# A change to a kernel

A Trainium2 kernel in raw Bass. Each change is traced through the code before it is run; then its result is given, and at the end why.

## The inputs

From the reference program:

~~~python
D_MODEL = 1024
BATCH = 1
SEQ = 256
DEPTH = 2
HEAD_DIM = 64
MOBA_HEADS = 8
MOBA_BLOCK = 256
MOBA_TOPK = 3
SB_HEADS = 8
MLA_HEADS = 8
MLA_Q_LORA = 256
MLA_KV_LORA = 128
MLA_NOPE = 64
MLA_ROPE = 32
MLA_V = 64
MLA_QK = MLA_NOPE + MLA_ROPE
ROPE_THETA = 500000.0
PARTIAL_ROT = HEAD_DIM // 4
Q_BLOCK = 128
D_FF = 2816
N_BRANCH = 3
BRANCH_W = 512
N_SUB = 3
EPS = 1e-6
MOBA_W = MOBA_HEADS * HEAD_DIM
SB_W = SB_HEADS * HEAD_DIM
SPLIT_1 = 3 * MOBA_W
SPLIT_2 = SPLIT_1 + 3 * SB_W
SPLIT_3 = SPLIT_2 + MLA_Q_LORA
SPLIT_4 = SPLIT_3 + MLA_KV_LORA
SPLIT_5 = SPLIT_4 + MLA_ROPE
N_IN = SPLIT_5 + N_BRANCH * D_MODEL
ROPE_THETA_2 = 10000.0
NORM_EPS = 1e-6
BIG = 1e9
NSA_HEADS = 8
NSA_KV_GROUPS = 2
NSA_HEADS_PER_GROUP = NSA_HEADS // NSA_KV_GROUPS
CMP_BLOCK = 32
CMP_STRIDE = 16
CMP_HIDDEN = 256
SLC_BLOCK = 64
SLC_TOPK = 16
WINDOW = 512
NSA_WIDTH = NSA_HEADS * HEAD_DIM
NSA_KV_WIDTH = NSA_KV_GROUPS * HEAD_DIM
DIFF_HEADS = 4
DIFF_QK_WIDTH = DIFF_HEADS * 2 * HEAD_DIM
def setup_inputs(seed=0):
    out = dict(first_inputs(seed))
    for name, value in second_inputs(seed + 1).items():
        if name != "x":
            out[name + "_2"] = value
    return out
def setup_inputs(seed=0):
    import zlib
    import numpy as np
    out = dict(_drawn_inputs(seed))
    spreads = {}
    factors = {'mla_q_norm': 4.281,
     'cmp_pos_k_2': 25.289,
     'cmp_k_w2_2': 2.675,
     'cmp_pos_v_2': 5.178,
     'diff_lq1_2': 4.712,
     'diff_lk1_2': 8.0,
     'diff_lq2_2': 3.483,
     'diff_lk2_2': 8.0,
     'diff_subln_2': 4.208,
     'sgu_norm_2': 8.0,
     'b_merge_2': 8.0,
     'sgu_b_2': 3.443,
     'ffn_norm_2': 2.92}
    for name, (base, spread) in spreads.items():
        noise = np.random.default_rng([zlib.crc32(name.encode()), seed]).standard_normal(out[name].shape)
        drawn = base * np.exp(spread * noise) if base else spread * noise
        out[name] = __import__('jax').numpy.asarray(drawn.astype(out[name].dtype))
    for name, factor in factors.items():
        out[name] = (out[name] * factor).astype(out[name].dtype)
    return out
~~~

## The kernel

This version passes the check below. Parts that the changes do not touch are left out, as marked.

~~~python
import math
from collections import Counter
from contextlib import ExitStack, contextmanager
import numpy as np
import concourse.bass as bass
from concourse import mybir
F32 = mybir.dt.float32
F32R = mybir.dt.float32r
I32 = mybir.dt.int32
ALU = mybir.AluOpType
ACT = mybir.ActivationFunctionType
AX = mybir.AxisListType
P = 128
S = 256
D = 1024
KD = D // P
DEPTH = 2
FF = 2816
HD = 64
HEADS = 8
NJ = FF // 256
TW = 2048
RING = 3
# ... lines 24 to 26 left out
MLA_QK = MLA_NOPE + MLA_ROPE
# ... lines 28 to 96 left out
    "tile_used": 75, "ug_ready": 1, "vq_ready": 1, "vr_ready": 1, "vs_ready": 1, "vsum_ready": 1, "wt_ready":
# ... lines 98 to 113 left out
        for turn, per in self.loops:
# ... lines 115 to 117 left out
    def counts(self, name):
        self.n[name] += 1
        return self.sems[name], UNIT.get(name, 1)
    def next(self, name, k=1):
        self.n[name] += k
        return self.sems[name], self.value(name, self.n[name])
    def nth(self, name, n):
        assert n >= 1, (name, n)
        return self.sems[name], self.value(name, n)
    @contextmanager
    def loop(self, count, per):
        before = Counter(self.n)
# ... lines 130 to 138 left out
def build(nc, w, ada, xin, cin, posin, const_in, block1_in, par1_in, block2_in, norms2_in, final_in, out):
    ctx = ExitStack()
    with ctx:
# ... lines 142 to 144 left out
        whi = sb("whi", [RING, TW], F32R)
        wlo = sb("wlo", [RING, TW], F32R)
        x = sb("x", [2, D])
        hx = sb("hx", [2, KD, S], F32R)
        hhi, hlo = hx[:, 0, :, :], hx[:, 1, :, :]
        yhi = sb("yhi", [2, 4, S], F32R)
# ... lines 151 to 157 left out
        set_a = sb("set_a", [20, S])
        set_b = sb("set_b", [12, S])
        bufA = sb("bufA", [2, 384])
        bufB = sb("bufB", [2, 384])
# ... lines 162 to 181 left out
        rsum = sb("rsum", [2, 2])
# ... lines 183 to 190 left out
        ps = ctx.enter_context(nc.psum_tensor("ps", [P, 8, 512], F32))
# ... lines 192 to 194 left out
        def c1(name):
            a, b = BLOCK1[name]
            return blk[:, a:b]
# ... lines 198 to 203 left out
        sq = set_a[:, 0:8, :]
# ... lines 205 to 260 left out
        cq_raw = set_a[:, 12:15, :]
        kr = merged[64:96, 7, :]
        gs = ff[:, :, :]
# ... lines 264 to 281 left out
        od = set_a[:, 8:12, :]
# ... lines 283 to 285 left out
        vg = set_a[:, 4:8, :].rearrange("p (t c) s -> p t (c s)", t=2)
# ... lines 287 to 292 left out
        early = adat[:, :, :].rearrange("p a (c s) -> p (a c) s", s=S)
        late = cact[:, :].rearrange("p (c s) -> p c s", s=S)
        def gates_at(n, half):
            return early[:, 4 * half:4 * half + 4, :] if n == 1 else late if (n, half) == (2, 1) else gs
# ... lines 297 to 303 left out
        class Instance:
            def __init__(self, q, k, units, scale, turns, values, pair_units, rows, double_turn, fused=False,
                         halves=True):
# ... lines 307 to 312 left out
        moba = Instance(q_moba, k_moba, 8, HD ** -0.5, 8, lambda u, kb: head_values(va, u, kb), 2,
                        lambda u: (64 * (u % 2), 64 * (u % 2) + 64), True)
        mla = Instance(q_mla, k_mla, 8, MLA_QK ** -0.5, 8, lambda u, kb: head_values(vm, u, kb), 2,
# ... lines 316 to 318 left out
        nsa = Instance(q_nsa, k_nsa, 16, HD ** -0.5, 16,
                       lambda u, kb: (v_slc, v_win)[nsa_branch(u)][:, kb, 128 + HD * (u // 8):128 + HD * (u // 8) + HD], 4,
                       lambda u: (64 * (u % 2), 64 * (u % 2) + 64), True)
        diff = Instance(q_sb, k_sb, 8, HD ** -0.5, 4, lambda u, kb: vb[:, kb, 128 * u:128 * u + 128], 1,
                        lambda u: (0, 128), False, fused=True)
        @block.sync
        def _(sp):
# ... lines 326 to 348 left out
        def _(pe):
            T = Tally(pe, sems)
            mm = nc.tensor.matmul
            free6 = [None]
            fresh_h = [False]
            def blocks(out_ap, pairs, start=True, stop=True, skip=False):
                last = None
                for i, (sh, sl, mh, ml) in enumerate(pairs):
                    first, end = i == 0, i == len(pairs) - 1
                    mm(out_ap, sh, mh, start=start and first, stop=False, skip_group_check=skip)
                    mm(out_ap, sh, ml, start=False, stop=False, skip_group_check=skip)
                    last = mm(out_ap, sl, mh, start=False, stop=stop and end, skip_group_check=skip)
                return last
            def tile():
                slot = T.n["lo_ready"] % RING
                pe.wait_ge(*T.next("lo_ready"))
                return slot
            def wait_bank6():
                if free6[0]:
                    pe.wait_ge(*T.nth(*free6[0]))
            def open_fill():
                k = T.n["fills"]
                T.n["fills"] += 1
# ... lines 372 to 378 stand in the diff
                        for i in range(chunks):
                            col = k * width + i * P
                            last = blocks(ps[:, bank, i * S:(i + 1) * S],
                                          [(whi[:, slot, col:col + P], wlo[:, slot, col:col + P],
                                            hhi[:, k, :], hlo[:, k, :])],
                                          start=(k == 0 and i == 0), stop=(k == KD - 1), skip=True)
# ... lines 385 to 395 stand in the diff
                                  [(hhi[:, k, t * P:(t + 1) * P], hlo[:, k, t * P:(t + 1) * P],
                                    whi[:, slot, k * S:(k + 1) * S], wlo[:, slot, k * S:(k + 1) * S])
                                   for k in range(KD)])
                return last
            def project(kind):
                slot = tile()
                bank = open_fill()
                last = features(bank, slot) if kind == "features" else tokens(bank, slot)
                last.then_inc(*T.counts("tile_used"))
# ... lines 405 to 436 left out
            def scores(ins, units):
                k = T.n["s_ready"]
                n = len(units)
                if units[0] >= 2:
                    pe.wait_ge(*T.nth("sm_ready", k + n - 2))
                for lo, hi, at in ((0, 128, slice(0, 128)), (128, 256, slice(128, 384))):
                    for i, u in enumerate(units):
                        last = mm(ps[:, (k + i) % 2, at], ins.q(u, lo, hi), ins.k(u, 0, hi), start=True, stop=True)
                        if lo:
                            last.then_inc(*T.counts("s_ready"))
            def turn(ins, u):
                k = T.n["t_ready"]
                pe.wait_ge(*T.next("p_ready"))
                back = 1 if ins.double_turn else 0
                if u > back:
                    pe.wait_ge(*T.nth("pt_ready", k - back))
                bank = 7 if ins.double_turn and u % 2 else 2
                src = bufB[:, 0 if ins.fused else u % 2, :]
                for i in range(3):
                    last = nc.tensor.transpose(ps[:, bank, i * P:(i + 1) * P], src[:, i * P:(i + 1) * P], ident)
                last.then_inc(*T.counts("t_ready"))
# ... lines 458 to 462 left out
            def weigh_whole(ins, u):
                open_pair()
                pe.wait_ge(*T.next("pt_ready"))
                o = ps[:, 3, 0:S]
                pT = bufC[:, u % 2, :]
                mm(o, ins.values(u, 0), pT[:, 0:256], start=True, stop=False, skip_group_check=True)
                mm(o[:, 128:256], ins.values(u, 1), pT[:, 256:384], start=False, stop=True, skip_group_check=True)\
                    .then_inc(*T.counts("o_ready"))
            def weigh(ins, u, ready, before=lambda u: None):
# ... lines 472 to 474 left out
                units = (u, u + 1)
# ... lines 476 to 482 left out
                for i in range(2):
                    mm(o[i], ins.values(units[i], 0), bufC[:, i, 0:256], start=first, stop=False,
                       skip_group_check=True)
                for i in range(2):
# ... lines 487 to 493 stand in the diff
                        elif s % 2 == 0:
                            scores(ins, (s, s + 1))
# ... lines 496 to 508 stand in the diff
            def sticks(beside):
                for s in range(HEADS + 3):
                    if s < HEADS and s % 2 == 0:
# ... lines 512 to 517 left out
                        for i in range(2):
                            mm(ps[:, (k + i) % 2, 256:384], k_sb(s + i, 128, 256), q_sb(s + i, 128, 256),
                               start=True, stop=True).then_inc(*T.counts("z_ready"))
# ... lines 521 to 541 stand in the diff
                if bank == 4:
                    pe.wait_ge(*T.nth("pj_out", T.n["fills"]))
                elif k >= 1:
                    pe.wait_ge(*T.nth("m_free", k))
                for i in range(4):
                    last = blocks(ps[:, bank + i // 2, (i % 2) * S:(i % 2 + 1) * S],
# ... lines 548 to 553 stand in the diff
            def wait_pairs():
                pe.wait_ge(*T.nth("y_ready", T.n["pairs"]))
            def output_projection(gate=None):
# ... lines 557 to 562 left out
                for c_ in range(2):
                    slot = tile()
                    rows(slot, 0, c_, 0)
                    rows(slot, 0, c_, 1).then_inc(*T.counts("tile_used"))
                pe.wait_ge(*T.next("ml_ready"))
                pe.wait_ge(*T.nth("pj_out", T.n["fills"]))
# ... lines 569 to 574 left out
                    rows(slot, 1, c_, 1).then_inc(*T.counts("tile_used"))
# ... lines 576 to 598 left out
                    features_wide(bank, slot).then_inc(*T.counts("tile_used"))
# ... lines 600 to 612 left out
                last.then_inc(*T.counts("tile_used"))
# ... lines 614 to 630 left out
            with T.loop(DEPTH, LAYER1):
# ... lines 632 to 636 left out
                for i in range(4):
                    project("features")
                    if i:
                        pe.wait_ge(*T.nth("pj_out", T.n["fills"] - 1))
                        rotate(c1("perm_moba"), set_a[:, 2 * i - 2:2 * i, :], ps[:, 6, :])
                project("tokens")
                pe.wait_ge(*T.nth("pj_out", T.n["fills"] - 1))
                rotate(c1("perm_moba"), set_a[:, 6:8, :], ps[:, 6, :])
                project("tokens")
# ... lines 646 to 662 stand in the diff
                    if s == 0:
                        slot = tile()
                        bank = open_fill()
                        blocks(ps[0:96, bank, 0:S], [(whi[:, slot, k * 96:(k + 1) * 96],
# ... lines 667 to 672 stand in the diff
                        mm(stat[:, 0, :], c1("inv256"), sq[:, 1, :], start=False, stop=True)
                        mm(stat[:, 1, :], c1("inv128"), sq[:, 2, :], start=True, stop=True)\
# ... lines 675 to 680 left out
                    elif s == 2:
                        slot = tile()
                        wait_h(3)
                        for i in range(4):
# ... lines 685 to 692 left out
                            last.then_inc(*T.counts("tile_used" if i == 3 else "part_ready"))
                        pe.wait_ge(*T.nth("pj_out", T.n["fills"] - 4))
                        rotate(c1("perm_mla")[64:96, 64:128], kr, ps[64:128, 6, 0:S])
                    elif s == 4:
# ... lines 697 to 707 left out
                        for t in range(2):
# ... lines 709 to 711 left out
                            last = blocks(ps[:, bank, :],
                                          [(smallhi[:, 512 + t * P:512 + (t + 1) * P],
# ... lines 714 to 737 stand in the diff
                merge_gate()
# ... lines 739 to 742 left out
            with T.loop(DEPTH, LAYER2) as layer:
# ... lines 744 to 748 left out
                pe.wait_ge(*T.nth("pj_out", T.n["fills"] - 1))
                rotate(c2("perm_half"), set_a[:, 0:2, :], ps[:, 6, :])
                project("features")
                pe.wait_ge(*T.nth("pj_out", T.n["fills"] - 1))
                rotate(c2("perm_half"), set_a[:, 2:4, :], ps[:, 6, :])
                for i in range(2):
                    slot = tile()
                    features(open_fill(), slot, chunks=1).then_inc(*T.counts("part_ready"))
                    tokens(open_fill(), slot).then_inc(*T.counts("tile_used"))
                    pe.wait_ge(*T.nth("pj_out", T.n["fills"] - 1))
                    rotate(c2("perm_half"), set_a[:, 8 + 2 * i:10 + 2 * i, :], ps[:, 6, :])
                slot = tile()
                features(open_fill(), slot, width=128, chunks=1).then_inc(*T.counts("tile_used"))
# ... lines 762 to 779 left out
                        last.then_inc(*T.counts("tile_used"))
# ... lines 781 to 823 left out
                pe.wait_ge(*T.nth("pj_out", T.n["fills"]))
                pe.wait_ge(*T.nth("rope_done", T.n["rot_ready"]))
                def beside_nsa(s):
# ... lines 827 to 829 left out
                    if s in (1, 3):
# ... lines 831 to 837 stand in the diff
                        return None
                    h = nsa_head(u)
                    return lambda o: mm(o, vcm[0:N_CMP, h // 4, :], pcT[:, 2 * h:2 * h + 2, :]
# ... lines 841 to 859 stand in the diff
                    pe.wait_ge(*T.next("sq_ready"))
                    for j in range(2):
# ... lines 862 to 868 stand in the diff
                    for n in range(2):
                        last = mm(ps[:, g // 2, (g % 2) * S + n * P:(g % 2) * S + (n + 1) * P],
# ... lines 871 to 876 stand in the diff
                merge_gate()
# ... lines 878 to 886 left out
        def _(act):
            T = Tally(act, sems)
            A = nc.scalar.activation
            def split_high():
# ... lines 891 to 893 left out
                if k - (RING - 1) >= 1:
                    act.wait_ge(*T.nth("tile_used", k - (RING - 1)))
                A(whi[:, slot, :], raw[:, slot, :], ACT.Copy).then_inc(*T.counts("hi_ready"))
            def split_ahead():
                if T.n["hi_ready"] < T.n["tile_used"] + RING:
                    split_high()
            def tile_done(wait=True):
                split_ahead()
                if wait:
                    act.wait_ge(*T.next("tile_used"))
                else:
                    T.n["tile_used"] += 1
            def taken(rows=P):
                bank = 4 + T.n["pj_out"] % 2
                return ps[0:rows, bank, :]
            def take(dst, scale=1.0, rows=P):
                A(dst, taken(rows).rearrange("p (a s) -> p a s", a=2) if len(dst.shape) == 3 else taken(rows),
                  ACT.Copy, scale=scale).then_inc(*T.counts("pj_out"))
# ... lines 912 to 986 left out
            def pair_taken(dst, n_units):
                T.n["o_ready"] += n_units
                act.wait_ge(*T.nth("o_ready", T.n["o_ready"]))
                A(dst, ps[:, 3, 0:S], ACT.Copy).then_inc(*T.counts("yhi_ready"))
            def exps(ins, u, t0):
                act.wait_ge(*T.next("sm_ready"))
                if u >= 2:
                    act.wait_ge(*T.nth("t_ready", t0 + (u // 2 if ins.fused else u - 1)))
                for i, (a, b) in enumerate(((0, 128), (128, 384))):
                    last = A(bufB[:, u % 2, a:b], bufA[:, u % 2, a:b], ACT.Exp, bias=nmax[:, u % 2, i:i + 1],
                             scale=-1.0, accum_out=esum[:, u % 2, i:i + 1])
                last.then_inc(*T.counts("e_ready"))
            def turned(ins, u, o0):
                act.wait_ge(*T.next("t_ready"))
                if u >= 2:
                    act.wait_ge(*T.nth("o_ready", o0 + u - 1))
                bank = 7 if ins.double_turn and u % 2 else 2
# ... lines 1004 to 1035 stand in the diff
                    if s < HEADS:
                        act.wait_ge(*T.next("zm_ready"))
                        if s >= 2:
                            act.wait_ge(*T.nth("r_ready", r0 + s - 1))
# ... lines 1040 to 1060 left out
            def gate_into(dst, n, half, i, free):
                tile_done()
                act.wait_ge(*T.nth("m_free", T.n["gates"] // 2 + free))
                c0 = n * KD + 4 * half + 2 * i
                bank = taken()
                for j in range(2):
                    last = A(dst[:, 2 * i + j, :], bank[:, j * S:(j + 1) * S], ACT.Tanh, scale=0.5,
                             bias=gate_b[:, c0 + j:c0 + j + 1])
                last.then_inc(*T.counts("pj_out"))
            def merge_step(k, n, half, later=False):
# ... lines 1071 to 1115 left out
                    act.wait_ge(*T.next("tile_used"))
# ... lines 1117 to 1127 left out
                T.n["tile_used"] += 1
# ... lines 1129 to 1145 left out
            with T.loop(DEPTH, LAYER1) as layer:
                sublayer_begin(modf[:, 0, 8:16], modf[:, 0, 0:8])
                with act.If(layer < 1):
                    act.wait_ge(sems["raw_full1"], 16)
                    A(whi[:, 1, :], raw[:, 1, :], ACT.Copy).then_inc(sems["hi_ready"], 1)
# ... lines 1151 to 1154 left out
                    take(set_a[:, 2 * i:2 * i + 2, :])
                for i in range(2):
# ... lines 1157 to 1178 stand in the diff
                        for i in range(3):
                            act.wait_ge(*T.next("t2_ready"))
# ... lines 1181 to 1191 left out
                    elif s == 4:
# ... lines 1193 to 1195 left out
                        act.wait_ge(*T.next("part_ready"))
                        take(vm[:, 0, :])
# ... lines 1198 to 1211 stand in the diff
                sublayer_begin(modf[:, 2, 8:16], modf[:, 2, 0:8])
                ffn(False)
            with T.loop(DEPTH, LAYER2) as layer:
# ... lines 1215 to 1272 left out
                def beside_nsa(s):
                    if s in (1, 3):
                        tile_done()
                        take(vb[:, :, (s // 2) * S:(s // 2 + 1) * S])
# ... lines 1277 to 1295 stand in the diff
                squares(od, 4, None, sq_od)
                act.drain()
# ... lines 1298 to 1306 left out
                A(rsum[:, 0, :], rsum[:, 0, :], ACT.Exp, scale=-0.5).then_inc(*T.counts("vr_ready"))
# ... lines 1308 to 1333 left out
        def _(v):
            T = Tally(v, sems)
            tt, ts, stt = nc.vector.tensor_tensor, nc.vector.tensor_scalar, nc.vector.scalar_tensor_tensor
# ... lines 1337 to 1348 left out
            def tile_done(wait=True):
                if T.n["lo_ready"] < T.n["tile_used"] + RING:
                    split_low()
                if wait:
                    v.wait_ge(*T.next("tile_used"))
                else:
                    T.n["tile_used"] += 1
# ... lines 1356 to 1446 left out
            def masks(ins, u, e0):
                bank = T.n["s_ready"] % 2
                v.wait_ge(*T.next("s_ready"))
                if u >= 2:
                    v.wait_ge(*T.nth("e_ready", e0 + u - 1))
                apart()
                for i, (a, b, m) in enumerate(((0, 128, c("negmask")[:, 128:256]), (128, 384, c("negmask")))):
                    last = nc.vector.tensor_tensor_reduce(bufA[:, u % 2, a:b], ps[:, bank, a:b], m, -ins.scale, 3e38,
                                                          ALU.add, ALU.min, nmax[:, u % 2, i:i + 1])
                last.then_inc(*T.counts("sm_ready"))
            def norms(ins, u, factor):
# ... lines 1458 to 1475 left out
            def pair_low(n, pair):
                v.wait_ge(*T.next("yhi_ready"))
                tt(ylo[:, n % 2, pair, :], ps[:, 3, 0:S],
# ... lines 1479 to 1498 stand in the diff
                    if 2 <= s <= HEADS + 1:
                        u = s - 2
                        v.wait_ge(*T.next("r_ready"))
                        tt(bufA[:, u % 2, :], bufA[:, u % 2, :], ps[:, 2, 0:384], ALU.add)\
                            .then_inc(*T.counts("arg_ready"))
# ... lines 1504 to 1510 left out
                    if 1 <= s <= HEADS:
                        u = s - 1
                        v.wait_ge(*T.next("l_ready"))
                        stt(out=bufB[:, u % 2, :], in0=bufA[:, u % 2, :], scalar=0.0, in1=bufB[:, u % 2, :],
                            op0=ALU.max, op1=ALU.add).then_inc(*T.counts("sp_ready"))
# ... lines 1516 to 1520 left out
            def merge_step(k, n, half, later=False, at=gs, bank=6):
# ... lines 1522 to 1539 left out
            def last_modulation(i):
                ada_unit(modc[:, 2, i:i + 1])
# ... lines 1542 to 1629 left out
                T.n["tile_used"] += 1
# ... lines 1631 to 1676 left out
            with T.loop(DEPTH, LAYER1) as layer:
# ... lines 1678 to 1691 left out
                tile_done(False)
                rope(set_a[:, 6:8, :], set_a[:, 6:8, :], rot6, over(cos1, 2), over(sin1, 2), rstd[:, :, :])
# ... lines 1694 to 1704 stand in the diff
                def beside_sticks(s):
                    if s == 0:
# ... lines 1707 to 1712 stand in the diff
                            stt(out=set_a[:, 4 + i, :], in0=cq_raw[:, i, :], scalar=g, in1=rstd[:, i // 2, :],
# ... lines 1714 to 1739 left out
                    if s < 8:
# ... lines 1741 to 1752 stand in the diff
                ffn(ada_units=2, ada_if=layer < DEPTH - 1, after=lambda: (gate_of(2, 0.5), new_gate()))
# ... lines 1754 to 1756 left out
            with T.loop(DEPTH, LAYER2) as layer:
# ... lines 1758 to 1822 left out
                tt(l30, l30, over(c("cmask01"), HEADS), ALU.mult).then_inc(*T.counts("cp_ready"))
                tile_done(False)
                T.n["pj_out"] += 1
                def beside_nsa(s):
# ... lines 1827 to 1859 stand in the diff
                               in1=yhi[:, 1, i, :].bitcast(F32), op0=ALU.mult, op1=ALU.subtract)
                last.then_inc(*T.counts("ol_ready"))
# ... lines 1862 to 1895 left out
        def _(g):
# ... lines 1897 to 1941 left out
    half = HD // 2
# ... lines 1943 to 2006 left out
    def merge(gates, g0, branch, n_, halves=(0, 1)):
        for half in halves:
# ... lines 2009 to 2027 left out
        last = inp["mix_w_branch"][l, 2]
# ... lines 2029 to 2051 left out
        for half in range(2):
# ... lines 2053 to 2113 left out
~~~

## The check

Each version is built for the chip and then run in the instruction-level simulator with its race detector on. The run must end, and the outputs must be finite and agree with the reference within bounds. A version can fail by a data race, a semaphore race, a deadlock, NaN or inf, wrong values, a read of memory that it has not written, or a refusal by the build. The simulator fills memory that was never written with NaN and refuses most reads of bytes that still belong to an earlier tile.

## Change 1, to the kernel above

~~~diff
--- before.py
+++ after.py
@@ -372,7 +372,7 @@
                 if k >= 2:
                     pe.wait_ge(*T.nth("pj_out", k - 1))
                 return 4 + k % 2
-            def features(bank, slot, width=256, nk=KD, chunks=2):
+            def features(bank, slot, width=256, chunks=2):
                 if fresh_h[0]:
                     for k in range(KD):
                         pe.wait_ge(*T.next("h_ready"))
@@ -385,11 +385,19 @@
                     fresh_h[0] = False
                     return last
                 for i in range(chunks):
-                    last = blocks(ps[:, bank, i * S:(i + 1) * S],
-                                  [(whi[:, slot, k * width + i * P:k * width + (i + 1) * P],
-                                    wlo[:, slot, k * width + i * P:k * width + (i + 1) * P],
-                                    hhi[:, k, :], hlo[:, k, :]) for k in range(nk)])
+                    last = chunk(bank, slot, i, width)
                 return last
+            def chunk(bank, slot, i, width=256):
+                return blocks(ps[:, bank, i * S:(i + 1) * S],
+                              [(whi[:, slot, k * width + i * P:k * width + (i + 1) * P],
+                                wlo[:, slot, k * width + i * P:k * width + (i + 1) * P],
+                                hhi[:, k, :], hlo[:, k, :]) for k in range(KD)])
+            def features_around(between):
+                slot = tile()
+                bank = open_fill()
+                chunk(bank, slot, 0)
+                between()
+                chunk(bank, slot, 1).then_inc(*T.counts("tile_used"))
             def tokens(bank, slot):
                 for t in range(2):
                     last = blocks(ps[:, bank, t * S:(t + 1) * S],
@@ -487,7 +495,7 @@
                     mm(o[i][:, 128:256], ins.values(units[i], 1), bufC[:, i, 256:384], start=False, stop=True,
                        skip_group_check=True).then_inc(*T.counts("o_ready"))
             def attend(ins, beside, before=lambda u: None, first_turn=lambda: None):
-                for s in range(ins.units + (2 if ins.fused else 3)):
+                for s in range(ins.units - 2):
                     if s < ins.units:
                         if not ins.halves:
                             scores(ins, (s,))
@@ -496,13 +504,13 @@
                     if s == 2:
                         first_turn()
                     if not ins.fused:
-                        if 2 <= s <= ins.units + 1:
+                        if s >= 2:
                             turn(ins, s - 2)
                         if s >= 4 and s % 2 == 0:
                             weigh(ins, s - 4, "pt_ready", before)
                     beside(s)
                     if ins.fused:
-                        if 1 <= s <= ins.units and s % 2 == 0:
+                        if s >= 2 and s % 2 == 0:
                             turn(ins, s // 2 - 1)
                         if s >= 3 and s % 2:
                             weigh_whole(ins, s // 2 - 1)
@@ -521,21 +529,22 @@
                     if s >= 4 and s % 2 == 0:
                         weigh(stick, s - 4, "w_ready")
                     beside(s)
-                    if 1 <= s <= HEADS:
-                        u = s - 1
-                        pe.wait_ge(*T.next("sp_ready"))
-                        if u >= 1:
-                            pe.wait_ge(*T.nth("arg_ready", T.n["r_ready"]))
-                        sp_ = bufB[:, u % 2, :]
-                        mm(ps[:, 2, 0:256], c1("neg_lower"), sp_[:, 0:256], start=True, stop=False,
-                           skip_group_check=True)
-                        mm(ps[:, 2, 128:256], c1("neg_ones"), sp_[:, 256:384], start=False, stop=True,
-                           skip_group_check=True)
-                        mm(ps[:, 2, 256:384], c1("neg_lower"), sp_[:, 256:384], start=True, stop=True,
-                           skip_group_check=True).then_inc(*T.counts("r_ready"))
+                    if 1 <= s < HEADS:
+                        sums(s - 1)
+            def sums(u):
+                pe.wait_ge(*T.next("sp_ready"))
+                if u >= 1:
+                    pe.wait_ge(*T.nth("arg_ready", T.n["r_ready"]))
+                sp_ = bufB[:, u % 2, :]
+                mm(ps[:, 2, 0:256], c1("neg_lower"), sp_[:, 0:256], start=True, stop=False,
+                   skip_group_check=True)
+                mm(ps[:, 2, 128:256], c1("neg_ones"), sp_[:, 256:384], start=False, stop=True,
+                   skip_group_check=True)
+                mm(ps[:, 2, 256:384], c1("neg_lower"), sp_[:, 256:384], start=True, stop=True,
+                   skip_group_check=True).then_inc(*T.counts("r_ready"))
             def merge_gate():
                 project("features")
-            def merge_branch(n, bank=6):
+            def merge_branch(n, bank=6, between=lambda: None):
                 slot = tile()
                 k = T.n["merges"]
                 T.n["merges"] += 1
@@ -548,6 +557,8 @@
                                   [(whi[:, slot, kk * 512 + i * P:kk * 512 + (i + 1) * P],
                                     wlo[:, slot, kk * 512 + i * P:kk * 512 + (i + 1) * P],
                                     yhi[:, n % 2, kk, :], ylo[:, n % 2, kk, :]) for kk in range(4)])
+                    if i == 0:
+                        between()
                 last.then_inc(*T.counts("tile_used"))
                 if bank == 6:
                     free6[0] = ("m_free", T.n["merges"])
@@ -646,17 +657,18 @@
                 pe.wait_ge(*T.nth("pj_out", T.n["fills"]))
                 pe.wait_ge(*T.nth("rope_done", T.n["rot_ready"]))
                 def beside_moba(s):
-                    if s < 4:
-                        project("features")
-                    elif s < 6:
-                        project("tokens")
-                    elif s == 6:
-                        project("features")
-                    elif s == 7:
-                        slot = tile()
-                        features(open_fill(), slot, width=128, chunks=1).then_inc(*T.counts("tile_used"))
+                    project("features" if s < 4 else "tokens")
                 attend(moba, beside_moba)
-                pe.wait_ge(*T.nth("pj_out", T.n["fills"]))
+                scores(moba, (6, 7))
+                turn(moba, 4)
+                weigh(moba, 2, "pt_ready")
+                features_around(lambda: turn(moba, 5))
+                slot = tile()
+                features(open_fill(), slot, width=128, chunks=1).then_inc(*T.counts("tile_used"))
+                turn(moba, 6)
+                weigh(moba, 4, "pt_ready")
+                turn(moba, 7)
+                pe.wait_ge(*T.nth("pj_out", T.n["fills"] - 1))
                 def rotate_q(i):
                     rotate(c1("perm_mla")[64:96, 64:128], set_a[64:96, 2 * i:2 * i + 2, :], ps[64:128, 6, :])
                 def beside_sticks(s):
@@ -667,6 +679,7 @@
                                                       wlo[:, slot, k * 96:(k + 1) * 96],
                                                       hhi[:, k, :], hlo[:, k, :]) for k in range(KD)])\
                             .then_inc(*T.counts("tile_used"))
+                        weigh(moba, 6, "pt_ready")
                         wait_bank6()
                         pe.wait_ge(*T.next("sq_ready", 2))
                         mm(stat[:, 0, :], c1("inv256"), sq[:, 0, :], start=True, stop=False)
@@ -714,24 +727,31 @@
                                             smalllo[:, 512 + t * P:512 + (t + 1) * P], wv[0], wv[1])])
                             last.then_inc(*T.counts("tile_used" if t == 1 else "part_ready"))
                             rotate_q(2 + t)
-                    elif s in (5, 8):
-                        if s == 5:
-                            wait_bank6()
+                    elif s == 5:
+                        wait_bank6()
                         merge_branch(0)
+                    elif s == 8:
+                        merge_branch(0, between=lambda: sums(7))
                 sticks(beside_sticks)
-                wait_pairs()
                 pe.wait_ge(*T.nth("pj_out", T.n["fills"]))
                 pe.wait_ge(*T.nth("rope_done", T.n["rot_ready"]))
                 pe.wait_ge(*T.next("kr_ready"))
                 def beside_mla(s):
-                    if s < 6:
-                        if s % 3 == 2:
-                            merge_branch(1)
-                        else:
-                            merge_gate()
-                    elif s in (6, 8):
+                    if s == 2:
+                        wait_pairs()
+                    if s % 3 == 2:
+                        merge_branch(1)
+                    else:
                         merge_gate()
                 attend(mla, beside_mla)
+                scores(mla, (6, 7))
+                turn(mla, 4)
+                weigh(mla, 2, "pt_ready")
+                features_around(lambda: turn(mla, 5))
+                turn(mla, 6)
+                weigh(mla, 4, "pt_ready")
+                features_around(lambda: turn(mla, 7))
+                weigh(mla, 6, "pt_ready")
                 merge_gate()
                 wait_pairs()
                 merge_branch(2)
@@ -831,7 +851,7 @@
                         project("tokens")
                     elif s in (5, 7):
                         project("features")
-                    elif s in (9, 11, 13, 15):
+                    elif s in (9, 11, 13):
                         merge_gate()
                 def compressed(u):
                     if nsa_branch(u):
@@ -841,19 +861,34 @@
                                         .rearrange("p a t -> p (a t)"), start=True, stop=False,
                                         skip_group_check=True)
                 attend(nsa, beside_nsa, compressed, lambda: pe.wait_ge(*T.next("ct_out")))
-                pe.wait_ge(*T.nth("pj_out", T.n["fills"]))
-                wait_pairs()
+                scores(nsa, (14, 15))
+                turn(nsa, 12)
+                weigh(nsa, 10, "pt_ready", compressed)
+                turn(nsa, 13)
+                def behind_13():
+                    turn(nsa, 14)
+                    weigh(nsa, 12, "pt_ready", compressed)
+                features_around(behind_13)
+                turn(nsa, 15)
+                pe.wait_ge(*T.nth("pj_out", T.n["fills"] - 1))
                 pe.wait_ge(*T.nth("rope_done", T.n["rot_ready"]))
                 def beside_diff(s):
                     if s in (0, 2):
                         project("tokens")
-                    elif s in (3, 4, 6, 8):
+                        if s == 0:
+                            weigh(nsa, 14, "pt_ready", compressed)
+                    elif s in (3, 4):
                         merge_gate()
-                    elif s in (5, 9):
-                        if s == 5:
-                            wait_bank6()
+                    elif s == 5:
+                        wait_bank6()
                         merge_branch(0)
                 attend(diff, beside_diff)
+                scores(diff, (6, 7))
+                features_around(lambda: turn(diff, 2))
+                weigh_whole(diff, 2)
+                features_around(lambda: turn(diff, 3))
+                weigh_whole(diff, 3)
+                merge_branch(0)
                 merge_gate()
                 wait_bank6()
                 for i in range(2):
@@ -862,7 +897,6 @@
                         last = mm(ps[:, 6 + i, j * S:(j + 1) * S], c2("inv128"), sq_od[:, 2 * i + j, :],
                                   start=True, stop=True)
                     last.then_inc(*T.counts("stat_ready"))
-                merge_gate()
                 pe.wait_ge(*T.next("vs_ready"))
                 pe.wait_ge(*T.next("wt_ready"))
                 for g in range(4):
@@ -871,6 +905,7 @@
                                   vg[:, n, g * P:(g + 1) * P], c2("sgu_wT")[:, g * P:(g + 1) * P],
                                   start=True, stop=True)
                 last.then_inc(*T.counts("sg_ready"))
+                merge_gate()
                 pe.wait_ge(*T.next("ol_ready"))
                 free6[0] = None
                 merge_branch(1)
@@ -1004,32 +1039,32 @@
                 A(bufC[:, u % 2, :], ps[:, bank, 0:384], ACT.Copy).then_inc(*T.counts("pt_ready"))
             def attend(ins, n, beside):
                 t0, o0 = T.n["t_ready"], T.n["o_ready"]
-                for s in range(ins.units + (2 if ins.fused else 3)):
-                    last = not ins.fused and ins.units - 1 <= s <= ins.units + 1
-                    if last:
-                        turned(ins, s - 2, o0)
+                for s in range(ins.units - 2):
                     split_ahead()
-                    if s < ins.units:
-                        exps(ins, s, t0)
+                    exps(ins, s, t0)
                     if not ins.fused:
-                        if 2 <= s < ins.units - 1:
+                        if s >= 2:
                             turned(ins, s - 2, o0)
                         if s >= 3 and (s - 2) % ins.pair_units == 0:
                             pair_taken(yhi[:, n % 2, (s - 3) // ins.pair_units, :], ins.pair_units)
                     beside(s)
                     if ins.fused:
-                        if 1 <= s <= ins.units and s % 2 == 0:
+                        if s >= 2 and s % 2 == 0:
                             turned(ins, s // 2 - 1, o0)
-            def sticks(n, beside):
-                r0, o0 = T.n["r_ready"], T.n["o_ready"]
+                return t0, o0
+            def sticks(n, beside, earlier=0):
+                r0, o0 = T.n["r_ready"], T.n["o_ready"] + earlier
                 for s in range(HEADS + 3):
-                    split_ahead()
+                    if s < HEADS:
+                        split_ahead()
                     if 2 <= s <= HEADS + 1:
                         u = s - 2
                         act.wait_ge(*T.next("arg_ready"))
                         if u >= 2:
                             act.wait_ge(*T.nth("o_ready", o0 + u - 1))
                         A(bufC[:, u % 2, :], bufA[:, u % 2, :], ACT.Exp).then_inc(*T.counts("w_ready"))
+                    if s >= HEADS:
+                        split_ahead()
                     latent = s in (2, 4)
                     if latent:
                         beside(s)
@@ -1157,22 +1192,28 @@
                     tile_done()
                     take(va[:, :, i * S:(i + 1) * S])
                 def beside_moba(s):
-                    if s >= 8:
-                        return
                     tile_done()
                     if s < 4:
                         take(set_b[:, 2 * s:2 * s + 2, :], scale=HD ** -0.5 if s < 2 else 1.0)
-                    elif s < 6:
+                    else:
                         take(vb[:, :, (s - 4) * S:(s - 3) * S])
-                    elif s == 6:
-                        take(cq_raw[:, 0:2, :])
-                    else:
-                        A(cq_raw[:, 2, :], taken()[:, 0:S], ACT.Copy).then_inc(*T.counts("pj_out"))
-                attend(moba, 0, beside_moba)
+                t0, o0 = attend(moba, 0, beside_moba)
+                exps(moba, 6, t0)
+                turned(moba, 4, o0)
+                pair_taken(yhi[:, 0, 1, :], 2)
+                split_ahead()
+                turned(moba, 5, o0)
+                exps(moba, 7, t0)
+                tile_done()
+                take(cq_raw[:, 0:2, :])
+                tile_done()
+                A(cq_raw[:, 2, :], taken()[:, 0:S], ACT.Copy).then_inc(*T.counts("pj_out"))
+                turned(moba, 6, o0)
+                pair_taken(yhi[:, 0, 2, :], 2)
+                turned(moba, 7, o0)
                 def beside_sticks(s):
                     if s == 0:
-                        A(sq[:, 0:2, :], cq_raw[:, 0:2, :], ACT.Square).then_inc(*T.counts("sq_ready"))
-                        A(sq[:, 2, :], cq_raw[:, 2, :], ACT.Square).then_inc(*T.counts("sq_ready"))
+                        pair_taken(yhi[:, 0, 3, :], 2)
                         root(2)
                         tile_done()
                         A(kr, ps[64:96, 4 + T.n["pj_out"] % 2, 0:S], ACT.Copy).then_inc(*T.counts("pj_out"))
@@ -1198,14 +1239,25 @@
                         tile_done()
                         take(vm[:, 1, :])
                         act.wait_ge(*T.next("kr_ready"))
-                sticks(1, beside_sticks)
-                def beside_mla(s):
-                    if s < 6:
-                        merge_step(s % 3, 1, s // 3)
-                    elif s in (6, 8):
-                        merge_step(s // 8, 2, 0)
+                act.drain()
+                A(sq[:, 0:2, :], cq_raw[:, 0:2, :], ACT.Square).then_inc(*T.counts("sq_ready"))
+                A(sq[:, 2, :], cq_raw[:, 2, :], ACT.Square).then_inc(*T.counts("sq_ready"))
+                sticks(1, beside_sticks, 2)
                 use_exp_tanh()
-                attend(mla, 2, beside_mla)
+                t0, o0 = attend(mla, 2, lambda s: merge_step(s % 3, 1, s // 3))
+                split_ahead()
+                turned(mla, 4, o0)
+                pair_taken(yhi[:, 0, 1, :], 2)
+                exps(mla, 6, t0)
+                turned(mla, 5, o0)
+                exps(mla, 7, t0)
+                merge_step(0, 2, 0)
+                split_ahead()
+                turned(mla, 6, o0)
+                pair_taken(yhi[:, 0, 2, :], 2)
+                turned(mla, 7, o0)
+                merge_step(1, 2, 0)
+                pair_taken(yhi[:, 0, 3, :], 2)
                 last_merge()
                 use_ln_exp()
                 output_projection(False)
@@ -1277,19 +1329,39 @@
                     elif s in (5, 7):
                         tile_done()
                         take(u_act[:, s - 5:s - 3, :])
-                    elif s in (9, 11, 13, 15):
+                    elif s in (9, 11, 13):
                         gate_into(gates_at(1, (s - 9) // 4), 1, (s - 9) // 4, (s - 9) // 2 % 2, 0)
-                attend(nsa, 0, beside_nsa)
+                t0, o0 = attend(nsa, 0, beside_nsa)
+                split_ahead()
+                exps(nsa, 14, t0)
+                turned(nsa, 12, o0)
+                pair_taken(yhi[:, 0, 2, :], 4)
+                turned(nsa, 13, o0)
+                exps(nsa, 15, t0)
+                turned(nsa, 14, o0)
+                gate_into(gates_at(1, 1), 1, 1, 1, 0)
+                turned(nsa, 15, o0)
                 def beside_diff(s):
                     if s in (0, 2):
                         tile_done()
                         take(vg[:, :, s // 2 * S:(s // 2 + 1) * S])
-                    elif s in (3, 4, 6, 8):
-                        half = s // 6
-                        gate_into(gs, 0, half, (3, 4, 6, 8).index(s) % 2, half)
-                    elif s in (5, 9):
+                        if s == 0:
+                            pair_taken(yhi[:, 0, 3, :], 4)
+                    elif s in (3, 4):
+                        gate_into(gs, 0, 0, s - 3, 0)
+                    elif s == 5:
                         tile_done(False)
-                attend(diff, 1, beside_diff)
+                t0, _ = attend(diff, 1, beside_diff)
+                o0 = T.n["o_ready"]
+                split_ahead()
+                turned(diff, 2, o0)
+                exps(diff, 6, t0)
+                exps(diff, 7, t0)
+                gate_into(gs, 0, 1, 0, 1)
+                split_ahead()
+                turned(diff, 3, o0)
+                gate_into(gs, 0, 1, 1, 1)
+                tile_done(False)
                 T.n["o_ready"] += 4
                 A(vg[:, :, :], vg[:, :, :], ACT.Gelu_apprx_tanh)
                 act.wait_ge(*T.next("y_ready", 8))
@@ -1479,20 +1551,24 @@
                    yhi[:, n % 2, pair, :].bitcast(F32), ALU.subtract).then_inc(*T.counts("y_ready"))
             def attend(ins, n, beside, factor=lambda u: None):
                 e0, o0 = T.n["e_ready"], T.n["o_ready"]
-                for s in range(ins.units + (2 if ins.fused else 3)):
-                    if s < ins.units:
-                        masks(ins, s, e0)
-                    if 1 <= s <= ins.units:
+                for s in range(ins.units - 2):
+                    early = ins.halves and s >= 2 and s % 2 == 0
+                    if early:
+                        norms(ins, s - 1, factor(s - 1))
+                    masks(ins, s, e0)
+                    if s >= 1 and not early:
                         norms(ins, s - 1, factor(s - 1))
                     if not ins.fused and s >= 3 and (s - 2) % ins.pair_units == 0:
                         pair_low(n, (s - 3) // ins.pair_units)
                     beside(s)
                     if ins.fused:
                         if s >= 3 and s % 2:
-                            v.wait_ge(*T.nth("o_ready", o0 + s // 2))
-                            nc.vector.tensor_copy(od[:, s // 2 - 1, :], ps[:, 3, 0:S])\
-                                .then_inc(*T.counts("y_ready"))
+                            whole_taken(s // 2 - 1, o0)
                 T.n["o_ready"] += ins.turns
+                return e0, o0
+            def whole_taken(u, o0):
+                v.wait_ge(*T.nth("o_ready", o0 + u + 1))
+                nc.vector.tensor_copy(od[:, u, :], ps[:, 3, 0:S]).then_inc(*T.counts("y_ready"))
             def sticks(n, beside):
                 w0 = T.n["w_ready"]
                 for s in range(HEADS + 3):
@@ -1694,11 +1770,22 @@
                 tile_done(False)
                 T.n["pj_out"] += 6
                 def beside_moba(s):
-                    if s < 8:
-                        tile_done(False)
-                        T.n["pj_out"] += 1
-                        last_modulation(s)
-                attend(moba, 0, beside_moba)
+                    tile_done(False)
+                    T.n["pj_out"] += 1
+                    last_modulation(s)
+                e0, _ = attend(moba, 0, beside_moba)
+                norms(moba, 5, None)
+                masks(moba, 6, e0)
+                masks(moba, 7, e0)
+                pair_low(0, 1)
+                norms(moba, 6, None)
+                tile_done(False)
+                norms(moba, 7, None)
+                last_modulation(6)
+                tile_done(False)
+                last_modulation(7)
+                T.n["pj_out"] += 2
+                pair_low(0, 2)
                 def rope_q(i):
                     q_ = set_a[64:96, 2 * i:2 * i + 2, :]
                     rope(q_, q_, rot6[64:96], over(cosm, 2), over(sinm, 2), rstd[64:96, :, :])
@@ -1707,6 +1794,7 @@
                         tile_done(False)
                         T.n["pj_out"] += 1
                         T.n["sq_ready"] += 2
+                        pair_low(0, 3)
                         root()
                         for i in range(3):
                             g = p1("q_norm", i, 1) if i < 2 else p1("kv_norm")
@@ -1741,12 +1829,21 @@
                         last_modulation(8 + s)
                 sticks(1, beside_sticks)
                 def beside_mla(s):
-                    if s < 6:
-                        merge_step(s % 3, 1, s // 3)
+                    merge_step(s % 3, 1, s // 3)
+                    if s < 5:
                         last_modulation(16 + s)
-                    elif s in (6, 8):
-                        merge_step(s // 8, 2, 0)
-                attend(mla, 2, beside_mla)
+                e0, _ = attend(mla, 2, beside_mla)
+                norms(mla, 5, None)
+                masks(mla, 6, e0)
+                masks(mla, 7, e0)
+                pair_low(2, 1)
+                norms(mla, 6, None)
+                last_modulation(21)
+                merge_step(0, 2, 0)
+                norms(mla, 7, None)
+                pair_low(2, 2)
+                merge_step(1, 2, 0)
+                pair_low(2, 3)
                 last_merge(lambda half: last_modulation(22 + half))
                 output_projection(False, lambda: (gate_of(1, 1.0), new_gate(), shift_scale(2), new_gain()))
                 sublayer_begin()
@@ -1827,33 +1924,52 @@
                     if s in (3, 5, 7, 9):
                         q_ = set_b[:, s - 3:s - 1, :]
                         rope(q_, q_, rot6, over(cos2, 2), over(sin2, 2), rstd[:, :, :])
-                    if s < 16 and s % 2:
+                    if s % 2:
                         tile_done(False)
                         T.n["pj_out"] += 1
                 def branch_gate(u):
                     return gts[:, :, 3 * nsa_head(u) + 1 + nsa_branch(u)]
-                attend(nsa, 0, beside_nsa, branch_gate)
+                e0, _ = attend(nsa, 0, beside_nsa, branch_gate)
+                norms(nsa, 13, branch_gate(13))
+                masks(nsa, 14, e0)
+                masks(nsa, 15, e0)
+                pair_low(0, 2)
+                norms(nsa, 14, branch_gate(14))
+                norms(nsa, 15, branch_gate(15))
+                tile_done(False)
+                T.n["pj_out"] += 1
                 def beside_diff(s):
                     if s in (0, 2):
                         tile_done(False)
                         T.n["pj_out"] += 1
-                    elif s in (3, 4, 5, 6, 8, 9):
-                        i = (3, 4, 5, 6, 8, 9).index(s)
-                        merge_step(i % 3, 0, i // 3)
-                attend(diff, 1, beside_diff)
+                    elif s == 1:
+                        pair_low(0, 3)
+                    else:
+                        merge_step(s - 3, 0, 0)
+                e0, o0 = attend(diff, 1, beside_diff)
+                norms(diff, 5, None)
+                masks(diff, 6, e0)
+                masks(diff, 7, e0)
+                norms(diff, 6, None)
+                norms(diff, 7, None)
+                whole_taken(2, o0)
+                merge_step(0, 0, 1)
+                merge_step(1, 0, 1)
+                whole_taken(3, o0)
+                merge_step(2, 0, 1)
                 v.wait_ge(*T.next("vq_ready"))
                 tt(rsum[:, 0, :], esum[:, :, 0], esum[:, :, 1], ALU.add).then_inc(*T.counts("vsum_ready"))
                 T.n["sq_ready"] += 2
+                v.wait_ge(*T.next("vr_ready"))
+                for t in range(2):
+                    last = ts(vg[:, t, :], vg[:, t, :], rsum[:, 0, t:t + 1], None, ALU.mult)
+                last.then_inc(*T.counts("vs_ready"))
                 split_low()
                 for i in range(2):
                     root()
                     for j in range(2):
                         tt(odt[:, 2 * i + j, :], od[:, 2 * i + j, :], rstd[:, j, :], ALU.mult)\
                             .then_inc(*T.counts("odt_ready"))
-                v.wait_ge(*T.next("vr_ready"))
-                for t in range(2):
-                    last = ts(vg[:, t, :], vg[:, t, :], rsum[:, 0, t:t + 1], None, ALU.mult)
-                last.then_inc(*T.counts("vs_ready"))
                 for i in range(4):
                     v.wait_ge(*T.next("oh_ready"))
                     last = stt(out=ylo[:, 1, i, :], in0=odt[:, i, :], scalar=lam[:, 5:6],
~~~

### Trace

1. The diff, in order.
- `features` loses `nk`; `chunk` and `features_around` are new (whi, wlo, hx, banks 4/5, `tile_used`).
- PE `attend` runs only `ins.units - 2` trips.
- `sums(u)` is split out; the unit 7 call moves into `merge_branch` (banks 2, 6, 7).
- Hand-written PE tails for moba, mla, nsa and diff. The last moba weigh moves to sticks s=0, the last nsa weigh to diff s=0. `wait_pairs` moves or goes. Two `pj_out` waits become `fills - 1`.
- The second late `merge_gate` moves behind the `sg_ready` matmuls.
- ACT: matching tails; `sticks(..., earlier)`; Squares moved behind `act.drain()`.
- DVE: `norms` before `masks` on even trips, matching tails, `whole_taken`, the `vs_ready` block moved up.

2. `chunk` has the same operands as the old loop body with nk = KD. In `features_around` chunk 0's group in bank 4/5 ends before `between()`. Chunk 1's start clears bits of that bank only after chunk 0 is complete, and the Trainium skill's PSUM page says that only bits, not data, are cleared. The turns write banks 2 or 7. Closed.

3. Moba up to the tail. PE scores at s=0,2,4 cover units 0..5, turns 0..3, and weigh(0) at s=4. ACT does exps 0..5, turned 0..3 and pair 0 at s=4. On trip s=2 DVE runs norms(1), which needs exps(1), which needs masks(1) from s=1. No cycle arises from the swap.

4. Moba tail, relative counts. scores(6,7) waits `sm_ready` 6 (masks 5). DVE norms(5) gives p 6; masks(6) needs e 5, masks(7) needs e 6; both exist. PE turn(4) gives t 5; ACT exps(6) waits t 5, so bufB[0] is free. weigh(2) gives o 3 and 4; turned(4) waits o 3, pair_taken waits o 4. turn(5) waits pt 4 (k=5, back=1), which is turned(3). exps(7) waits t 6. turn(6) waits p 7 (norms 6 after exps 6) and pt 5. weigh(4) gives o 6; turned(6) waits o 5, turned(7) waits o 6. turn(7) waits p 8 and pt 6. No wait points backwards.

5. Tile supply there. Let t tiles be used before the tail. The two next tiles already have lo copies. DVE's first tail tile_done makes t+3, needing ACT's `split_ahead()` before turned(5), which sits before any wait on the tail's tiles. The next split follows ACT's wait for t+1. DVE norms(7) precedes the second split. Is PE starved? Sticks s=0 needs t+3, which is there.

6. Deferred moba pair. PE weigh(6) runs in sticks s=0. Its bufC reads must precede ACT's `A(bufC...)` at s=2, which waits on o only for u >= 2. ACT's `pair_taken(yhi[:, 0, 3, :], 2)` at s=0 waits o 8 first. `o0` is 6 + earlier 2 = 8, so later waits are exact. DVE pair_low(0,3) follows its own split_low, whose tile and hi exist. Closed by the s=0 pair_taken.

7. Squares. cq_raw is written by ACT and then read by ACT; turned, pair_taken and `act.drain()` stand between. They write set_a chunks 0..2, where moba q lived; ACT has waited t 8, issued after scores(6,7), and matmuls complete in order per the Trainium skill's TensorE page. Both `sq_ready` increments remain.

8. y readers. merge_branch(0) at sticks s=5 follows the stick weigh at s=4, whose open_pair should wait for pair 3; its body is left out, though one bank 3 region requires it. mla's merge_branch(1) at s=2 is preceded by `wait_pairs()`, before mla opens a pair. In diff, weigh_whole(0) at s=3 opens a pair before merge_branch(0) at s=5, after DVE's pair_low(0,3) at s=1.

9. sums(7) between chunks of merge_branch(0). It waits `sp_ready` 8, from DVE s=8, which needs `l_ready` 8 from ACT, apparently made at s=7 beside `zm_ready` 8. Could DVE's beside(8) stand before sp_ready? The call is in left-out lines; the printed order has arg and sp parts early, so nothing shows it. `arg_ready` 7 comes from DVE before that. Bank 2 is disjoint from 6/7.

10. mla tail. If `halves` is false for it, its single scores leave k=6, and scores(6,7) waits sm 6, covering both banks. turn(4) waits pt 4 or less; weigh(2) opens after pair_low 0; ACT turned(4), pair 1, exps(6); turn(5) waits pt 5, turned(5), exps(7). DVE masks(6), masks(7), pair_low(2,1), norms(6), merge_step(0), norms(7). turn(7) waits p 8 and pt 7; ACT turned(6) needs o 5 from weigh(4), before that turn on PE. weigh(6) needs pair_low(2,2), before merge_step(1) on DVE. yhi index 0 equals 2%2. last_modulation covers 16..20, 21, then 22 and 23.

11. nsa tail. weigh(10) yields o 12; ACT turned(12) needs 11, pair 2 needs 12. turn(13) waits pt 12. Inside the fill, turn(14) needs p 15, which follows exps(14); weigh(12) needs pt 14 and pair_low(0,2), both independent of this tile. turned(14) waits o 13, turned(15) waits o 14. DVE masks(15) needs e 14. Eight odd-trip tiles: seven plus one. Correct.

12. diff. attend's ACT `o0` is taken before pair 3 is counted, giving 12 instead of 16. Does a wait use it? The loop calls turned only for u 0 and 1, with no o wait; the tail takes `o0 = T.n["o_ready"]` afterwards, 16. exps(6), exps(7) wait t 3, turn(2). weigh_whole(2) needs whole_taken(1), done at s=5. turn(3) needs norms(7). weigh_whole(3) needs whole_taken(2), before the merges on DVE. vg (set_a 4:8) is taken while weigh(14) may read pcT and values; where those live is left out. pcT's 16 by 128 words exceed those four chunks, so no overlap is shown.

13. End of layer 2. PE now waits vs_ready before the second gate; DVE gives it after vr_ready, before root. Does ACT need that gate or odt_ready before vr_ready? Lines 1298 to 1306 are left out. Of what is printed, the ACT chain needs y_ready 8 and likely vsum_ready, both of which DVE gives first. No cycle appears.

14. Ranking: nothing printed fails. The riskiest new access is the deferred weigh reading bufC across a phase boundary, closed by pair_taken at s=0 in both places. The residual risk is a deadlock around vs_ready or sums(7), in unprinted order. The forecast is a pass.

Verdict before the run: it passes the check (chance of passing: 77 in 100).

### Result

The version passed the check. It also gave the right result on a Trainium2 chip.

## Why change 1 passed

A near version failed with a data race:

~~~text
RaceCondition: Single-core race (core 0)
READ(set_a) without proper synchronization with prior op WRITE(set_a) which is Activation instruction #183, but this READ is only synchronized with Activation instructions through #182.
Prior Instruction I-7646 : ACT Activation wait:S[tile_used]>=R[Activation_tmp_7643] out=[dt.float32@set_a_set+3072:[[5120, 128], [1, 512]]] in=[dt.float32@ps_set+2048:[[4096, 128], [1, 512]], 0, 1, 0] func=ActivationFunctionType.Copy  update:S[pj_out]++1
Current Instruction I-7668 : ACT Activation out=[dt.float32@set_a_set:[[5120, 128], [1, 512]]] in=[dt.float32@set_a_set+3072:[[5120, 128], [1, 512]], 0, 1, 0] func=ActivationFunctionType.Square  update:S[sq_ready]++1
~~~

From that version to this one:

~~~diff
--- before.py
+++ after.py
@@ -1053,6 +1053,6 @@
                             turned(ins, s // 2 - 1, o0)
                 return t0, o0
-            def sticks(n, beside):
-                r0, o0 = T.n["r_ready"], T.n["o_ready"]
+            def sticks(n, beside, earlier=0):
+                r0, o0 = T.n["r_ready"], T.n["o_ready"] + earlier
                 for s in range(HEADS + 3):
                     if s < HEADS:
@@ -1240,7 +1240,8 @@
                         take(vm[:, 1, :])
                         act.wait_ge(*T.next("kr_ready"))
+                act.drain()
                 A(sq[:, 0:2, :], cq_raw[:, 0:2, :], ACT.Square).then_inc(*T.counts("sq_ready"))
                 A(sq[:, 2, :], cq_raw[:, 2, :], ACT.Square).then_inc(*T.counts("sq_ready"))
-                sticks(1, beside_sticks)
+                sticks(1, beside_sticks, 2)
                 use_exp_tanh()
                 t0, o0 = attend(mla, 2, lambda s: merge_step(s % 3, 1, s // 3))
~~~

The tightest place is where ACT writes `cq_raw` and then reads it. The tail issues `take(cq_raw[:, 0:2, :])`, then the `cq_raw[:, 2, :]` copy, `turned(moba, 6, o0)`, `pair_taken` and `turned(moba, 7, o0)`. The two Squares now stand before `sticks`, so ahead of its `zm_ready` waits.

The printed waits between are met by PE's last fill, its turns and its weighs. PE issues those before its `pj_out` wait of `fills - 1`. The last fill in `open_fill` waits only `k - 1`, one short of that take's increment. Nothing therefore carries the take's completion back to ACT.

The near version lacked `act.drain()`. Its message names that pair: I-7646, the Copy to `set_a_set+3072` (chunk 12, the start of `cq_raw`), and I-7668, the Square reading there, ordered only through #182. The Skill's PSUM page says that a drain waits for the engine to go fully idle. With it the version passed. The rule, an engine's own write needs a completion wait or drain before its read, comes from the message; the drain's effect is from the page.

The same edit adds `earlier=2`. ACT has counted 6 `o_ready` when `sticks` starts, so `o0` is 8 and unit 2 waits 9. With 6 it would wait 7, already met by `weigh(moba, 6, ...)`, and `bufC` could be rewritten early. That fault alone: not run.

The trace in hindsight. The forecast was right. Step 7 reached the deciding place and quoted `act.drain()`, but listed "turned, pair_taken" beside it; both stood there in the near version too, and it raced, so only the drain orders the pair. Step 14 then ranked the `bufC` access as riskiest. Step 6 counted `o0` as 8 correctly.

Step 12's remark that `pcT` exceeds four chunks does not exclude an overlap, since a larger buffer can still overlap; its place is left out. Step 8 (`open_pair`), step 9 (`sticks` order), step 10 (`halves`) and step 13 (ACT lines before `vr_ready`) also rested on left-out lines. The pass settles their doubts for the simulator's check; the chip run gave the right result.

To carry over. When a read is moved ahead of a phase's waits on the same engine that wrote the data, trace whether any remaining wait carries that write's completion back, or a drain stands between; instructions in between are not enough.
